# A change to a kernel

A Trainium2 kernel in raw Bass. Each change is traced through the code before it is run; then its result is given, and at the end why.

## The inputs

From the reference program:

~~~python
D_MODEL = 1024
BATCH = 1
SEQ = 256
DEPTH = 2
HEAD_DIM = 64
N_Q_HEADS = 8
N_KV_HEADS = 2
GQA_GROUP = N_Q_HEADS // N_KV_HEADS
ATTN_WIDTH = N_Q_HEADS * HEAD_DIM
KV_WIDTH = N_KV_HEADS * HEAD_DIM
QKV_COLS = ATTN_WIDTH + 2 * KV_WIDTH
CONV_WIDTH = D_MODEL - ATTN_WIDTH
IN_COLS = QKV_COLS + 3 * CONV_WIDTH
D_FF = 2752
BLOCK = 128
WINDOW = 128
N_BUCKETS = 32
MAX_DISTANCE = 128
GRID_W = 64
ROPE_THETA = 10000.0
SHORT_K = 3
HYENA_EMB = 33
HYENA_FILTER_WIDTH = 64
HYENA_MIN_DECAY = math.log(1e-2) / 0.3
HYENA_MAX_DECAY = math.log(1e-2) / 1.5
EPS = 1e-6
NEG_INF = -1e30
N_EVEN = (DEPTH + 1) // 2
N_ODD = DEPTH // 2
N_HEADS = D_MODEL // HEAD_DIM
A_HEADS = N_HEADS // 2
A_BRANCHES = ((128, 1), (512, 4), (2048, 16))
B_HEADS = N_HEADS - A_HEADS
B_Q_RANK = D_MODEL // 4
IDX_HEADS = 8
IDX_DIM = 32
TOPK_MAX = 256
C_HEADS = N_HEADS
C_KV_HEADS = C_HEADS // 8
C_WINDOW = 128
D_FF_2 = 2816
NUM_BUCKETS = 32
MAX_DISTANCE_2 = 2048
N_EVEN_2 = (DEPTH + 1) // 2
def setup_inputs(seed=0):
    out = dict(first_inputs(seed))
    for name, value in second_inputs(seed + 1).items():
        if name != "x":
            out[name + "_2"] = value
    return out
def setup_inputs(seed=0):
    import zlib
    import numpy as np
    out = dict(_drawn_inputs(seed))
    spreads = {}
    factors = {'rel_table': 2.869,
     'a_qk_g': 8.0,
     'a_sink': 8.0,
     'b_conv_b': 5.644,
     'c_qk_g': 8.0,
     'd_conv_b': 3.372,
     'd_f_b1': 3.349,
     'd_f_b2': 3.477,
     'd_f_b3': 3.146,
     'd_f_freq': 4.665,
     'final_g_2': 2.867,
     'hyb_cq_g_2': 4.24,
     'swa_sinks_2': 4.274}
    for name, (base, spread) in spreads.items():
        noise = np.random.default_rng([zlib.crc32(name.encode()), seed]).standard_normal(out[name].shape)
        drawn = base * np.exp(spread * noise) if base else spread * noise
        out[name] = __import__('jax').numpy.asarray(drawn.astype(out[name].dtype))
    for name, factor in factors.items():
        out[name] = (out[name] * factor).astype(out[name].dtype)
    return out
~~~

## The kernel

This version passes the check below. Parts that the changes do not touch are left out, as marked.

~~~python
import math
from contextlib import ExitStack
import numpy as np
import concourse.bass as bass
from concourse import mybir
F32 = mybir.dt.float32
BF16 = mybir.dt.bfloat16
ALU = mybir.AluOpType
ACT = mybir.ActivationFunctionType
AX = mybir.AxisListType
P = 128
D = 1024
KD = D // P
S = 256
TT = S // P
NFF = 22
# ... lines 17 to 20 left out
TAKEN = -3e38
SCALE = HD ** -0.5
IDX_SCALE = 32 ** -0.5 * 8 ** -0.5
# ... lines 24 to 27 left out
AHEAD = 2
LAG = 2
# ... lines 30 to 50 left out
STAGES = [("ffn", 66), ("ab", 26), ("ffn", 66), ("ffn", 66), ("cd", 26), ("ffn", 66),
          ("ffn", 66), ("hy", 33), ("ffn", 66), ("ffn", 66), ("sw", 18), ("ffn", 66)]
FIRST = []
# ... lines 54 to 57 left out
NT = _n
def spread(first, last, slots):
    blocks = [(g, k) for g in range(first, last) for k in range(KD)]
# ... lines 61 to 66 left out
    if kind in ("ab", "cd"):
# ... lines 68 to 74 left out
MIXERS = {
# ... lines 76 to 81 left out
def build(nc, stream, wmod, par, cst, cst0, xT, crow, out):
    scratch = nc.dram_tensor("bias_rows", (4, 16, 512), F32)
    with ExitStack() as ctx:
        def sb(name, shape, dt=F32):
            return ctx.enter_context(nc.sbuf_tensor(name, shape, dt))
        def sem(name):
            return ctx.enter_context(nc.semaphore(name))
# ... lines 89 to 94 left out
        ones = sb("ones", [P, P])
        x = sb("x", [P, KD, S])
        sq = sb("sq", [P, KD, S])
        proj = sb("proj", [P, 23, S])
        h_hi = sb("h_hi", [P, KD, S], BF16)
        h_lo = sb("h_lo", [P, KD, S], BF16)
        a_hi = sb("a_hi", [P, LAG + 1, S], BF16)
        a_lo = sb("a_lo", [P, LAG + 1, S], BF16)
        cq_hi = sb("cq_hi", [P, 2, S], BF16)
        cq_lo = sb("cq_lo", [P, 2, S], BF16)
        qb = sb("qb", [P, 4, S])
        biasT = sb("biasT", [P, 16, 384])
        par_s = sb("par_s", [P, PAR_W])
        cst_s = sb("cst_s", [P, CST_W])
# ... lines 109 to 116 stand in the diff
        nbias = sb("nbias", [P, 2, TT])
        den = sb("den", [P, 2, TT])
        esink = sb("esink", [P, 2, TT])
        KR = sb("KR", [P, TT, 512])
        KI = sb("KI", [P, TT, 512])
# ... lines 122 to 124 left out
        widx = sb("widx", [P, TT, 8])
        warmed = sb("warmed", [1, 1])
        eps_col = sb("eps_col", [P, 1])
        h = proj[:, 0:KD, :]
        oh_s = biasT[:].rearrange("p h c -> p (h c)")[:, 0:HOT]
        late_s = sq[:].rearrange("p k s -> p (k s)")[:, 0:CST0_W - HOT]
        wide = biasT[:].rearrange("p h c -> p (h c)")
        zc = qb
        neg_sink = sb("neg_sink", [P, 24])
        spare = proj[:].rearrange("p c s -> p (c s)")
        f_rows = wide[0:16, HOT:2 * HOT].rearrange("h (s j) -> h s j", s=4)
        f_taps = spare[:, 2816:4864].rearrange("p (d t c) -> p d t c", d=2, t=TT)
# ... lines 137 to 143 stand in the diff
        YN = wide[:, 5120:6144].rearrange("p (t c) -> p t c", t=TT)
        ytmp = prob[:].rearrange("p b t s -> p (b t s)").rearrange("p (t c) -> p t c", t=TT)
        relu = modw[:].rearrange("p k n -> p (k n)")[:, 0:2048].rearrange("p (r b s) -> p r b s", r=2, b=4)
        sqh = sq
        def fh(l):
# ... lines 149 to 151 left out
        acc = ctx.enter_context(nc.psum_tensor("acc", [P, 4 * 512], F32))
        pw = [ctx.enter_context(nc.psum_tensor(f"pw{i}", [P, 512], F32)) for i in range(LAG + 1)]
        pssq = ctx.enter_context(nc.psum_tensor("pssq", [P, 512], F32))
# ... lines 155 to 157 left out
        def pa(name, i=0, w=1, rows=P):
            o, _ = PAR_AT[name]
            return par_s[0:rows, o + i:o + i + w]
# ... lines 161 to 166 left out
        accv = acc[:].rearrange("p (k s) -> p k s", s=S)
        land_load = [sem(f"land_load{i}") for i in range(LAND)]
        hi_ready, lo_ready = sem("hi_ready"), sem("lo_ready")
        triple_used = sem("triple_used")
        mod_load = [sem(f"mod_load{i}") for i in range(MODR)]
        mod_used = sem("mod_used")
        cond_in = sem("cond_in")
        taps_out = sem("taps_out")
        sums_set = sem("sums_set")
        spectrum_ready = sem("spectrum_ready")
        decay_in = sem("decay_in")
        mod_done = sem("mod_done")
        par_in, rest_in, cst_in, cst0_in, x_in = sem("par_in"), sem("rest_in"), sem("cst_in"), sem("cst0_in"), sem("x_in")
        zeros_set = sem("zeros_set")
# ... lines 181 to 186 stand in the diff
        a_hi_ready, act_ready = sem("a_hi_ready"), sem("act_ready")
        x_updated, acc_done = sem("x_updated"), sem("acc_done")
        proj_mm, proj_evac = sem("proj_mm"), sem("proj_evac")
        mix_mm, mix_dve, mix_act = sem("mix_mm"), sem("mix_dve"), sem("mix_act")
        qk_ready, mask_ready = sem("qk_ready"), sem("mask_ready")
        scores_ready, nb_ready, exp_done, p_ready = sem("scores_ready"), sem("nb_ready"), sem("exp_done"), sem("p_ready")
        pT_ready, ptb_ready, pv_done, o_evac = sem("pT_ready"), sem("ptb_ready"), sem("pv_done"), sem("o_evac")
        dve_step = sem("dve_step")
        recip_ready, root_ready, ln_done = sem("recip_ready"), sem("root_ready"), sem("ln_done")
        out_saved = sem("out_saved")
        ffn_no, proj_no, head_no = {}, {}, {}
        nf = np_ = nh = 0
        for i, (kind, _) in enumerate(STAGES):
# ... lines 200 to 206 left out
        NSTAGE = len(STAGES)
        STAGE_OF = {kind: i for i, (kind, _) in enumerate(STAGES)}
        AFTER = [FIRST[i] + -(-blocks // 3) for i, (_, blocks) in enumerate(STAGES)]
        BIAS_IN = {"ab": 16, "hy": 48, "sw": 64}
        ROOT = {}
        for i, (kind, _) in enumerate(STAGES):
            ROOT["norm", i] = len(ROOT) + 1
            if kind == "cd":
                ROOT["filter"] = len(ROOT) + 1
# ... lines 216 to 221 stand in the diff
        @block.sync
        def _(sp):
            sp.dma_start(condb[:], bass.AP(crow.tensor, 0, [[0, P], [1, D]])).then_inc(cond_in, 16)
            def load_mod(g, k):
                if g * KD + k >= MODR:
                    sp.wait_ge(mod_used, g * KD + (k - MODR + 1))
                sp.dma_start(modw[:, k % MODR, :], wmod[g, k]).then_inc(mod_load[k % MODR], 16)
            def load_triple(t, slot):
                if t >= LAND:
                    sp.wait_ge(lo_ready, t * 3 - 3 * (LAND - 1))
                sp.dma_start(land[:, slot].rearrange("p b n -> p (b n)"), stream[t]).then_inc(land_load[slot], 16)
            for k in range(4):
                load_mod(0, k)
            sp.dma_start(x[:], xT).then_inc(x_in, 16)
            sp.dma_start(par_s[:, 0:PAR_FIRST], par[:, 0:PAR_FIRST]).then_inc(par_in, 16)
# ... lines 237 to 244 left out
            sp.dma_start(par_s[:, PAR_FIRST:PAR_W], par[:, PAR_FIRST:PAR_W]).then_inc(rest_in, 16)
            sp.dma_start(oh_s[0:33, :], cst0[0:33, 0:HOT]).then_inc(cst0_in, 16)
            for i, (kind, blocks) in enumerate(STAGES):
                mods = MOD_AT[i] if i in MOD_AT else []
                for n, t in enumerate(range(FIRST[i] + AHEAD, AFTER[i] + AHEAD)):
                    for g, k in mods[n] if n < len(mods) else []:
                        load_mod(g, k)
                    if t < NT:
                        load_triple(t, t % LAND)
                    if i == 0 and n == 1:
                        sp.dma_start(cst_s[:], cst).then_inc(cst_in, 16)
                    if i == 2 and n == 0:
                        sp.wait_ge(ssq_ready, 3)
                        sp.dma_start(late_s, cst0[:, HOT:CST0_W]).then_inc(decay_in, 16)
            sp.wait_ge(affine_ready, KD * (NSTAGE + 1))
            sp.dma_start(out, h).then_inc(out_saved, 16)
            sp.wait_ge(out_saved, 16)
        @block.gpsimd
        def _(pool):
            g = nc.gpsimd
            g.memset(eps_col[:], EPS)
            g.memset(ones[:], 1.0)
            g.memset(zeros[:], 0.0).then_inc(zeros_set, 1)
# ... lines 268 to 271 left out
            for sets, before in (([(0, 0, 8)], None), ([(1, 0, 8), (2, 8, 8)], "cd"), ([(3, 0, 16)], "hy")):
                if before is not None:
                    pool.wait_ge(scores_ready, head_no[STAGE_OF[before]] + len(MIXERS[before]["heads"]))
# ... lines 275 to 280 left out
        def _(pe):
            mm = nc.tensor.matmul
            def await_triple(t, blocks=3):
                pe.wait_ge(lo_ready, 3 * t + blocks)
            def product(o, lhs, rhs, start, stop):
                mm(o, lhs[0], rhs[0], start=start, stop=False, skip_group_check=True)
                mm(o, lhs[0], rhs[1], start=False, stop=False, skip_group_check=True)
                return mm(o, lhs[1], rhs[0], start=False, stop=stop, skip_group_check=True)
            def weights(t, b, i, j, n=P):
                return [r[:, t % RING, b, i * n + j.start:i * n + j.stop] for r in (ring_hi, ring_lo)]
            def hidden(k, j=slice(0, S)):
                return [h_hi[:, k, j], h_lo[:, k, j]]
# ... lines 293 to 311 left out
            def filter_spectrum():
                pe.wait_ge(sums_set, 2)
                mm(pw[2][:], ones[:], f_sq[:, 0, :], start=True, stop=True).then_inc(filt_mm, 1)
                spectrum(f_sum, f_dif).then_inc(filt_mm, 1)
            def spectrum(a, b):
                for c, src in enumerate((a, b)):
                    for jt in range(TT):
                        for tt in range(TT):
# ... lines 320 to 325 stand in the diff
                    m = mm(pssq[:, 0:S], ones[:], sq[:, k, :], start=(k == 0), stop=(k == KD - 1))
                m.then_inc(ssq_ready, 1)
            def ffn(i):
                f0, t0 = ffn_no[i] * NFF, FIRST[i]
                def up(j):
                    await_triple(t0 + j, 1)
                    if f0 + j > LAG:
# ... lines 333 to 343 stand in the diff
                    if k == 0:
                        pe.wait_ge(act_ready, f0 + j + 1)
                        await_triple(t0 + j, 3)
                    m = product(accv[:, k, :], weights(t0 + j, 2, k, slice(0, P)),
                                [a_hi[:, j % (LAG + 1), :], a_lo[:, j % (LAG + 1), :]],
                                start=(j == 0 and k % 2 == 0), stop=(j == NFF - 1))
                    if k == KD - 1:
                        m.then_inc(triple_used, 1)
                    return m
                for j in range(NFF):
                    if i == 2 and j in LAYER_AT:
# ... lines 355 to 361 stand in the diff
                    for j in range(NFF - LAG, NFF):
                        for k in (2 * b, 2 * b + 1):
                            m = down(j, k)
                    if b < 3:
                        m.then_inc(acc_done, 1)
            def project(i, kind):
                n0, m0 = proj_no[i], MIXERS[kind]
# ... lines 369 to 377 stand in the diff
                    if c in m0["values"]:
                        for tt in range(TT):
                            for k in range(KD):
                                m = product(bank[:, tt * P:(tt + 1) * P], hidden(k, slice(tt * P, (tt + 1) * P)),
                                            weights(t, c % 3, k, slice(0, P)), start=(tt == 0 and k == 0), stop=(k == KD - 1))
                                if tt == k == 0:
                                    first_of_next()
                    else:
                        for k in range(KD):
                            if c == 0:
                                pe.wait_ge(h_ready, KD * i + k + 1)
# ... lines 389 to 392 left out
                    m.then_inc(proj_mm, 1)
            def attention(i, kind):
                heads = MIXERS[kind]["heads"]
                pe.wait_ge(proj_evac, proj_no[i] + MIXERS[kind]["chunks"])
# ... lines 397 to 400 left out
                def scores(n):
                    qc, a, kc, vc, bias, masked, _, oc = heads[n]
                    g = head_no[i] + n
                    src = qb if masked else proj
# ... lines 405 to 431 left out
                def values(n):
# ... lines 433 to 438 left out
                    for kt in range(TT):
                        q0 = S - seen(kind, 0) if kt else 0
                        m = mm(acc[64 * a:64 * a + 64, o + q0:o + S], proj[:, vc, kt * P + 64 * a:kt * P + 64 * a + 64],
                               probT[:, g % 2, kt * S:(kt + 1) * S - q0], start=(kt == 0), stop=(kt == TT - 1),
                               skip_group_check=True)
# ... lines 444 to 465 left out
            def head_norms(step):
# ... lines 467 to 471 left out
                for c in range(5):
                    m = mm(accv[:, c, :], cs("blk"), sqh[:, c, :], start=(c % 2 == 0), stop=True, skip_group_check=True)
                    if c == 0:
                        m.then_inc(triple_used, 1)
                m.then_inc(mix_mm, 1)
            def long_conv():
# ... lines 478 to 483 left out
                pe.wait_ge(mix_act, 1)
                spectrum(ztok, ztok).then_inc(mix_mm, 1)
                pe.wait_ge(mix_dve, 5)
                for ct in range(4):
                    o = pw[ct // 2][:, (ct % 2) * S:(ct % 2 + 1) * S]
                    for n, (src, tab) in enumerate(((YR, "Ci"), (YN, "Si"))):
                        for jt in range(TT):
                            m = mm(o, src[:, jt, ct * P:(ct + 1) * P], cs(tab, jt * S, S),
                                   start=(n == jt == 0 and ct % 2 == 0), stop=(n == 1 and jt == TT - 1),
                                   skip_group_check=True)
                m.then_inc(mix_mm, 1)
            def indexer(i):
# ... lines 496 to 501 left out
                await_triple(t)
# ... lines 503 to 506 left out
                m.then_inc(triple_used, 1)
                await_triple(t + 1, 1)
# ... lines 509 to 512 left out
                for tt in range(TT):
                    for k in range(KD):
                        m = product(pssq[:, tt * 8:(tt + 1) * 8], hidden(k, slice(tt * P, (tt + 1) * P)),
                                    weights(t + 1, 0, k, slice(512, 520), 8), start=(k == 0 and tt == 0), stop=(k == KD - 1))
                m.then_inc(mix_mm, 1)
                for r in range(4):
                    tt, hc = r // 2, r % 2
                    pe.wait_ge(mix_act, 2 + r)
                    for b in range(4):
                        m = mm(acc[:, b * 512:b * 512 + S], proj[32 * b:32 * b + 32, 12 + hc, tt * P:(tt + 1) * P],
                               proj[32 * b:32 * b + 32, 22, :], start=True, stop=True)
                    m.then_inc(mix_mm, 1)
# ... lines 525 to 531 stand in the diff
                    continue
                if kind == "ab":
                    pe.wait_ge(cst_in, 16)
                    filter_start()
                if kind == "cd":
# ... lines 537 to 553 left out
        def _(act):
            fn = nc.scalar.activation
# ... lines 556 to 558 left out
            fn(condb[:], condb[:], ACT.Silu).then_inc(cond_done, 1)
            def bias_rows():
                act.wait_ge(rest_in, 16)
                for which, n in enumerate((8, 8, 8, 16)):
                    act.wait_ge(filt_mm, which + 1)
                    fn(f_rows[0:n, which, :], acc[0:n, which * 512:(which + 1) * 512], ACT.Copy, scale=8.0).then_inc(rows_ready, 1)
            def filter_layer(l):
                act.wait_ge(filt_dve, l + 1)
                fn(fh(l), ft(0), ACT.Sin).then_inc(filt_act, 1)
            def filter_squares():
                act.wait_ge(sums_set, 1)
                fn(f_sq, f_sq, ACT.Square).then_inc(filt_act, 1)
            def root(what, t):
                act.wait_ge(recip_ready, 6 if what == "filter" else what[1] + 1 + (what[1] > 4))
                fn(t, t, ACT.Sqrt).then_inc(root_ready, 1)
            def inverse_root(dst, src, scale, step):
                act.wait_ge(mix_mm, step)
                fn(dst, src, ACT.Ln, scale=scale, bias=eps_col[:, 0:1]).then_inc(ln_done, 1)
                inverse_roots.append(step)
                act.wait_ge(ln_done, len(inverse_roots))
                fn(dst, dst, ACT.Exp, scale=-0.5).then_inc(root_ready, 1)
            inverse_roots = []
            def warm(func):
                fn(warmed[:], ones[0:1, 0:1], func)
            def squares(n):
# ... lines 584 to 590 stand in the diff
                    root(("norm", n), rs[:])
                for k in range(KD if n < NSTAGE else 0):
                    act.wait_ge(affine_ready, KD * n + k + 1)
                    if n < 6:
                        ins = fn(h_hi[:, k, :], h[:, k, :], ACT.Identity, bias=modT[:, 3 * n, k:k + 1])
                    else:
                        ins = fn(h_hi[:, k, :], h[:, k, :], ACT.Copy)
                    ins.then_inc(h_hi_ready, 1)
                if n < NSTAGE and STAGES[n][0] in ("ffn", "sw"):
                    warm(ACT.Silu if STAGES[n][0] == "ffn" else ACT.Exp)
            def split_high(t):
                if t >= NT:
                    return
                act.wait_ge(land_load[t % LAND], 16 * (t // LAND + 1))
                if t >= RING:
                    act.wait_ge(triple_used, t - RING + 1)
# ... lines 607 to 617 stand in the diff
            for i, (kind, blocks) in enumerate(STAGES):
                norm(i)
                if i == 0:
                    split_high(1)
                if kind == "ab":
                    bias_rows()
                if kind == "ffn":
                    for j in range(NFF):
                        silu(ffn_no[i], j)
                        if i == 2 and j - 1 in LAYER_AT:
                            filter_layer(LAYER_AT.index(j - 1))
                            warm(ACT.Silu)
                        if i == 2 and j == TAP_AT[-1] + 2:
                            filter_squares()
                    continue
                for c in range(MIXERS[kind]["chunks"]):
                    if c % 3 == 0:
# ... lines 635 to 642 stand in the diff
                    act.wait_ge(mix_mm, 4)
                    fn(ztok.rearrange("p t c -> p (t c)"), acc[:, 0:1024], ACT.Copy).then_inc(mix_act, 1)
                if kind == "hy":
                    inverse_root(rs[:], accv[:, 0, :], 1.0 / 256, 7)
# ... lines 647 to 653 stand in the diff
                            act.wait_ge(mix_dve, 8 + r - 2)
                        fn(relu[:, r % 2], acc[:].rearrange("p (b s) -> p b s", b=4)[:, :, 0:S], ACT.Relu).then_inc(mix_act, 1)
                for t in range(FIRST[i] + c // 3 + AHEAD + 1, AFTER[i]):
                    split_high(t)
                heads = MIXERS[kind]["heads"]
                for n in range(len(heads) + 1):
                    g = head_no[i] + n
                    if n < len(heads):
# ... lines 662 to 665 left out
                        for tt in range(TT):
                            w = seen(kind, tt)
                            ins = fn(prob[:, g % 2, tt, 0:w], pw[g % 2][:, tt * S:tt * S + w], ACT.Exp, scale=SCALE,
                                     bias=nbias[:, g % 2, tt:tt + 1], accum_out=den[:, g % 2, tt:tt + 1])
                        if sink is not None:
                            ins = fn(esink[:, g % 2, :], nbias[:, g % 2, :], ACT.Exp, bias=sink_col(sink))
                        ins.then_inc(exp_done, 1)
                    if n >= 1:
# ... lines 674 to 678 left out
                        fn(probT[:, b, 0:w], acc[:, b * 512:b * 512 + w], ACT.Copy).then_inc(ptb_ready, 1)
                for t in range(AFTER[i], AFTER[i] + AHEAD):
                    split_high(t)
            norm(NSTAGE)
        @block.vector
        def _(dve):
            v = nc.vector
            steps = [0]
            def done(ins):
                steps[0] += 1
# ... lines 689 to 697 stand in the diff
            def filter_layer(l):
                dve.wait_ge(filt_mm, 5 + l)
                done(v.tensor_scalar(ft(0), pssq[0:64, 0:S], pa("fb", l, 1, 64), pa("ff", 0, 1, 64), ALU.add, ALU.mult))
                done(v.tensor_scalar(ft(1), ft(0), 1 / (2 * math.pi), MAGIC, ALU.mult, ALU.add))
                done(v.tensor_scalar(ft(1), ft(1), MAGIC, None, ALU.subtract))
                done(v.scalar_tensor_tensor(ft(2), ft(1), -TWO_PI_HI, ft(0), ALU.mult, ALU.add))
                done(v.scalar_tensor_tensor(ft(2), ft(1), -TWO_PI_LO, ft(2), ALU.mult, ALU.add))
                v.tensor_scalar(ft(0), ft(2), 3.1415925, -3.1415925, ALU.min, ALU.max).then_inc(filt_dve, 1)
            def filter_tap(n):
                dve.wait_ge(filt_mm, 8 + n)
                v.tensor_tensor(f_taps[:, n // 2, n % 2, :], pssq[:], c0("decay", (n % 2) * 512, 512), ALU.mult).then_inc(taps_out, 1)
            def filter_sums():
# ... lines 710 to 712 left out
                v.tensor_tensor(f_dif, f_taps[:, 1], f_taps[:, 0], ALU.subtract).then_inc(sums_set, 1)
            def filter_squares():
                dve.wait_ge(filt_act, 4)
                done(v.tensor_tensor(f_sq[:, 0:2, :], f_sq[:, 0:2, :], f_sq[:, 2:4, :], ALU.add))
                v.tensor_tensor(f_sq[:, 0, :], f_sq[:, 0, :], f_sq[:, 1, :], ALU.add).then_inc(sums_set, 1)
# ... lines 718 to 720 left out
            def filter_spectrum():
                dve.wait_ge(filt_mm, 13)
                for jt in range(TT):
                    v.tensor_tensor(KR[:, jt, :], acc[:, jt * 512:(jt + 1) * 512], norm_c, ALU.mult)
                    ins = v.tensor_tensor(KI[:, jt, :], acc[:, (2 + jt) * 512:(3 + jt) * 512], norm_c, ALU.mult)
                ins.then_inc(spectrum_ready, 1)
            def mod_block(g, k):
# ... lines 728 to 732 left out
                if k == KD - 1:
                    o = PAR_AT["bmod"][0]
                    dve.wait_ge(mod_used, g * KD + KD)
                    v.tensor_tensor(modT[:, g, :], macc[:, g % 2, :], par_s[:, o + g * KD:o + (g + 1) * KD],
                                    ALU.add).then_inc(mod_done, 1)
            def mods(i, n):
                for g, k in MOD_AT[i][n] if i in MOD_AT else []:
                    mod_block(g, k)
# ... lines 741 to 747 stand in the diff
                if n == 0:
                    dve.wait_ge(x_in, 16)
                    split_low(0)
                late = n and STAGES[n - 1][0] == "ffn"
                if late:
                    split_low(AFTER[n - 1] - 1 + AHEAD, blocks=(0,))
                if n:
                    root_of(n)
                else:
                    dve.wait_ge(root_ready, ROOT["norm", 0])
                for k in range(KD + 2):
                    if k < KD:
                        g = ada[:, 0, k:k + 1] if n < 6 else pa("ng2", (n - 6) * KD + k) if n < NSTAGE else pa("fg", k)
                        v.scalar_tensor_tensor(h[:, k, :], x[:, k, :], g, rs[:], ALU.mult, ALU.mult).then_inc(affine_ready, 1)
                    if k >= 2 and n < NSTAGE:
                        c = k - 2
                        dve.wait_ge(h_hi_ready, KD * n + c + 1)
                        if n < 6:
                            ins = v.scalar_tensor_tensor(h_lo[:, c, :], h[:, c, :], modT[:, 3 * n, c:c + 1], h_hi[:, c, :],
                                                         ALU.add, ALU.subtract)
                        else:
                            ins = v.tensor_tensor(h_lo[:, c, :], h[:, c, :], h_hi[:, c, :], ALU.subtract)
                        ins.then_inc(h_ready, 1)
                if late:
                    split_low(AFTER[n - 1] - 1 + AHEAD, blocks=(1, 2))
            def split_low(t, blocks=range(3)):
                if t >= NT:
                    return
                for b in blocks:
                    dve.wait_ge(hi_ready, 3 * t + b + 1)
                    v.tensor_tensor(ring_lo[:, t % RING, b, :], land[:, t % LAND, b, :], ring_hi[:, t % RING, b, :],
                                    ALU.subtract).then_inc(lo_ready, 1)
            def split_output(c, n):
                done(v.tensor_copy(h_hi[:, c:c + n, :], sq[:, c:c + n, :]))
                done(v.tensor_tensor(h_lo[:, c:c + n, :], sq[:, c:c + n, :], h_hi[:, c:c + n, :], ALU.subtract))
            def residual(i):
                if i < 6:
                    dve.wait_ge(mod_done, 3 * i + 3)
                    done(v.tensor_scalar(ada[:, 2, :], modT[:, 3 * i + 2, :], 1.0 if i % 3 == 1 else 0.5, None, ALU.mult))
                for k in range(KD):
                    if k % 2 == 0 and k < KD - 2:
# ... lines 789 to 803 stand in the diff
                        filter_layer(LAYER_AT.index(j))
                    if i == 2 and j in TAP_AT:
                        filter_tap(TAP_AT.index(j))
                    if i == 2 and j == TAP_AT[-1] + 1:
                        filter_sums()
                    if i == 2 and j == TAP_AT[-1] + 3:
# ... lines 810 to 816 stand in the diff
                gated(NFF - 1)
            def head_norms(i, kind, step):
                dve.wait_ge(proj_evac, proj_no[i] + 5)
                v.tensor_tensor(sqh[:, 0:5, :], proj[:, 0:5, :], proj[:, 0:5, :], ALU.mult).then_inc(mix_dve, 1)
                r = sqh[:, 0:5, :]
                dve.wait_ge(root_ready, ROOT[kind])
                g = "aqg" if kind == "ab" else "cqg"
                v.scalar_tensor_tensor(proj[:, 0:4, :], proj[:, 0:4, :], pa(g, 0), r[:, 0:4, :], ALU.mult, ALU.mult)
                return v.scalar_tensor_tensor(proj[:, 4, :], proj[:, 4, :], pa(g, 1), r[:, 4, :], ALU.mult, ALU.mult)
            def rope():
                dve.wait_ge(mix_mm, 3)
                for c in range(5):
                    v.tensor_tensor(sqh[:, c, :], accv[:, c, :], cs("sin"), ALU.mult)
                    ins = v.tensor_tensor(proj[:, c, :], proj[:, c, :], cs("cos"), ALU.mult)
                done(ins)
                v.tensor_tensor(proj[:, 0:5, :], proj[:, 0:5, :], sqh[:, 0:5, :], ALU.add).then_inc(qk_ready, 1)
            def short_conv(dst, src, w, b, n):
                for c in range(n):
                    ins = v.tensor_scalar(dst[:, c, :], src[:, c, :], pa(w, n + c), pa(b, c), ALU.mult, ALU.add)
                done(ins)
                for c in range(n):
                    ins = v.scalar_tensor_tensor(dst[:, c, 1:S], src[:, c, 0:S - 1], pa(w, c), dst[:, c, 1:S], ALU.mult, ALU.add)
                done(ins)
                for c in range(n):
                    ins = v.scalar_tensor_tensor(dst[:, c, 0:S - 1], src[:, c, 1:S], pa(w, 2 * n + c), dst[:, c, 0:S - 1],
                                                 ALU.mult, ALU.add)
                done(ins)
            def gated_conv(i):
                dve.wait_ge(proj_evac, proj_no[i] + 18)
# ... lines 846 to 849 left out
            def hyena(i):
                dve.wait_ge(proj_evac, proj_no[i] + 18)
                short_conv(ucv, proj[:, 6:18, :], "dcw", "dcb", 12)
                v.tensor_tensor(zc[:], ucv[:, 4:8, :], ucv[:, 8:12, :], ALU.mult).then_inc(mix_dve, 1)
# ... lines 854 to 861 left out
                v.tensor_tensor(YN, YN, ytmp, ALU.subtract).then_inc(mix_dve, 1)
                dve.wait_ge(mix_mm, 6)
                for c in range(4):
                    ins = v.scalar_tensor_tensor(sq[:, 4 + c, :], zc[:, c, :], pa("skip", c),
                                                 pw[c // 2][:, (c % 2) * S:(c % 2 + 1) * S], ALU.mult, ALU.add)
                ins.then_inc(qk_ready, 1)
# ... lines 868 to 870 left out
            def topk(i):
                dve.wait_ge(proj_evac, proj_no[i] + 14)
                v.tensor_tensor(sqh[:, 0:2, :], proj[:, 12:14, :], proj[:, 12:14, :], ALU.mult).then_inc(mix_dve, 1)
                dve.wait_ge(root_ready, ROOT["hy"])
                for k in range(2):
                    ins = v.scalar_tensor_tensor(sqh[:, k, :], proj[:, 12 + k, :], pa("hcq", k), rs[:], ALU.mult, ALU.mult)
# ... lines 877 to 880 left out
                for r in range(4):
                    tt, hc = r // 2, r % 2
                    dve.wait_ge(mix_act, 3 + r)
                    for b in range(4):
                        ins = v.scalar_tensor_tensor(msk[:, tt, :], relu[:, r % 2, b, :], widx[:, tt, 4 * hc + b:4 * hc + b + 1],
# ... lines 886 to 890 left out
                for n in range(TOPK // 8):
                    for tt in range(TT):
                        ins = v.max(top8[:, tt, :], msk[:, tt, :])
                    done(ins)
                    for tt in range(TT):
                        ins = v.match_replace(msk[:, tt, :], top8[:, tt, :], msk[:, tt, :], TAKEN)
                    done(ins)
                v.tensor_scalar(msk[:], msk[:], 0.5 * TAKEN, 8 * NEG, ALU.is_gt, ALU.mult).then_inc(mask_ready, 1)
            def attention(i, kind):
                heads = MIXERS[kind]["heads"]
                def row_max(n):
# ... lines 902 to 904 left out
                    if seen(kind, 0) == S:
                        ins = v.tensor_reduce(mx[:, b, :], pw[b][:].rearrange("p (t s) -> p t s", s=S), AX.X, ALU.max)
                    else:
                        for tt in range(TT):
                            ins = v.tensor_reduce(mx[:, b, tt:tt + 1], pw[b][:, tt * S:tt * S + seen(kind, tt)], AX.X, ALU.max)
                    done(ins)
                    if sink is None:
                        ins = v.tensor_scalar(nbias[:, b, :], mx[:, b, :], -SCALE, None, ALU.mult)
                    else:
                        ins = v.tensor_scalar(nbias[:, b, :], mx[:, b, :], -SCALE, neg_sink[:, sink:sink + 1], ALU.mult, ALU.min)
                    ins.then_inc(nb_ready, 1)
                def normalise(n):
# ... lines 917 to 922 left out
                    for tt in range(TT):
                        w = seen(kind, tt)
                        ins = v.tensor_scalar(prob[:, b, tt, 0:w], prob[:, b, tt, 0:w], den[:, b, tt:tt + 1], None, ALU.mult)
                    ins.then_inc(p_ready, 1)
                for n in range(len(heads) + 3):
# ... lines 928 to 932 left out
                    if m >= 1 and m % 2 == 1 and m < len(heads):
# ... lines 934 to 938 left out
                        v.tensor_tensor(h_lo[:, oc, :], acc[:, o:o + S], h_hi[:, oc, :], ALU.subtract).then_inc(o_evac, 1)
            dve.wait_ge(cond_done, 1)
            for g in range(MOD0):
                for k in range(KD):
# ... lines 943 to 945 left out
                    if (g, k) == (1, 3):
                        dve.wait_ge(ssq_ready, 1)
                        done(v.tensor_scalar(rs[:], pssq[:, 0:S], 1.0 / D, EPS, ALU.mult, ALU.add))
                        v.reciprocal(rs[:], rs[:]).then_inc(recip_ready, 1)
            for i, (kind, blocks) in enumerate(STAGES):
                norm(i)
                if kind == "ab":
                    sinks()
                if kind == "ffn":
                    if i == 0:
                        split_low(1)
# ... lines 957 to 963 stand in the diff
                            filter_spectrum()
                    if kind == "ab":
                        head_norms(i, kind, 1).then_inc(qk_ready, 1)
                        gated_conv(i)
# ... lines 968 to 1050 left out
    for name, src in (("aqg", "a_qk_g"), ("cqg", "c_qk_g")):
# ... lines 1052 to 1070 left out
def _stream(a):
    f = np.float32
    blocks = np.zeros((NT, 3, P, D), f)
# ... lines 1074 to 1077 left out
    def ffn(t, w1, w3, w2):
# ... lines 1079 to 1093 left out
    for i, (kind, _) in enumerate(STAGES):
# ... lines 1095 to 1100 left out
        if kind in ("ab", "cd"):
# ... lines 1102 to 1141 left out
~~~

## The check

Each version is built for the chip and then run in the instruction-level simulator with its race detector on. The run must end, and the outputs must be finite and agree with the reference within bounds. A version can fail by a data race, a semaphore race, a deadlock, NaN or inf, wrong values, a read of memory that it has not written, or a refusal by the build. The simulator fills memory that was never written with NaN and refuses most reads of bytes that still belong to an earlier tile.

## Change 1, to the kernel above

~~~diff
--- before.py
+++ after.py
@@ -109,8 +109,9 @@
         modT = sb("modT", [P, NMOD, KD])
         ada = sb("ada", [P, 3, KD])
         rs = sb("rs", [P, S])
-        sig = sb("sig", [P, 2, S])
-        act_in = sb("act_in", [P, 2, S])
+        gu = sb("gu", [P, 2, 2, S])
+        rsT = sb("rsT", [P, TT])
+        rsI = sb("rsI", [P, TT])
         prob = sb("prob", [P, 2, TT, S])
         probT = sb("probT", [P, 2, TT * S])
         mx = sb("mx", [P, 2, TT])
@@ -137,7 +138,8 @@
         f_sq = f_taps.rearrange("p d t c -> p (d t) c")
         f_sum = qb[:].rearrange("p k s -> p (k s)").rearrange("p (t c) -> p t c", t=TT)
         f_dif = prob[:].rearrange("p b t s -> p (b t s)").rearrange("p (t c) -> p t c", t=TT)
-        norm_c = sig[:].rearrange("p a s -> p (a s)")
+        sig, act_in = gu[:, :, 0, :], gu[:, :, 1, :]
+        norm_c = gu[:, 0].rearrange("p a s -> p (a s)")
         ucv = wide[:, 0:3072].rearrange("p (c s) -> p c s", s=S)
         ztok = wide[:, 3072:4096].rearrange("p (t c) -> p t c", t=TT)
         YR = wide[:, 4096:5120].rearrange("p (t c) -> p t c", t=TT)
@@ -181,6 +183,7 @@
         cond_done = sem("cond_done")
         filt_mm, filt_dve, filt_act = sem("filt_mm"), sem("filt_dve"), sem("filt_act")
         rows_ready, rows_saved, bias_in = sem("rows_ready"), sem("rows_saved"), sem("bias_in")
+        scaled, sum_ready, rsT_mm, rsT_ready = sem("scaled"), sem("sum_ready"), sem("rsT_mm"), sem("rsT_ready")
         sq_ready, ssq_ready = sem("sq_ready"), sem("ssq_ready")
         affine_ready, h_hi_ready, h_ready = sem("affine_ready"), sem("h_hi_ready"), sem("h_ready")
         gu_ready, silu_done, gated_ready = sem("gu_ready"), sem("silu_done"), sem("gated_ready")
@@ -216,6 +219,8 @@
             if kind in ("ab", "cd", "hy"):
                 ROOT[kind] = len(ROOT) + 1
         ROOT["norm", NSTAGE] = len(ROOT) + 1
+        def deferred(n):
+            return 6 <= n < NSTAGE
         def seen(kind, tt):
             return P if kind in ("hy", "sw") and tt == 0 else S
         block = ctx.enter_context(nc.Block())
@@ -320,6 +325,15 @@
                             m = mm(acc[:, (2 * c + jt) * 512:(2 * c + jt + 1) * 512],
                                    cs("CS"[c], tt * 256 + jt * P, P), src[:, tt, :], start=(tt == 0), stop=(tt == TT - 1))
                 return m
+            def sumsq_of_sum(n):
+                pe.wait_ge(sum_ready, n - 5)
+                mm(pssq[:, 0:S], ones[:], sq[:, 0, :], start=True, stop=True).then_inc(ssq_ready, 1)
+            def turn_root(n):
+                pe.wait_ge(root_ready, ROOT["norm", n])
+                for tt in range(TT):
+                    m = mm(pssq[:, tt:tt + 1], rs[0:1, tt * P:(tt + 1) * P], ones[0:1, 0:1], start=(tt == 0), stop=True,
+                           skip_group_check=True)
+                m.then_inc(rsT_mm, 1)
             def sumsq(n):
                 for k in range(KD):
                     pe.wait_ge(sq_ready, KD * n + k + 1)
@@ -333,11 +347,22 @@
                         pe.wait_ge(act_ready, f0 + j - LAG)
                     for b in range(2):
                         if b:
+                            if j == 1 and deferred(i):
+                                sumsq_of_sum(i)
                             await_triple(t0 + j, 2)
                         for k in range(KD):
                             if j == 0 and b == 0:
                                 pe.wait_ge(h_ready, KD * i + k + 1)
                             m = product(pw[j % (LAG + 1)][:, b * S:(b + 1) * S], weights(t0 + j, b, k, slice(0, P)), hidden(k),
+                                        start=(b == 0 and k == 0), stop=(k == KD - 1))
+                    m.then_inc(gu_ready, 1)
+                def up_first():
+                    for k in range(KD):
+                        pe.wait_ge(h_ready, KD * i + k + 1)
+                        for b in range(2):
+                            if k == 0:
+                                await_triple(t0, b + 1)
+                            m = product(pw[0][:, b * S:(b + 1) * S], weights(t0, b, k, slice(0, P)), hidden(k),
                                         start=(b == 0 and k == 0), stop=(k == KD - 1))
                     m.then_inc(gu_ready, 1)
                 def down(j, k):
@@ -355,7 +380,11 @@
                         filter_layer(LAYER_AT.index(j))
                     if i == 2 and j in TAP_AT:
                         filter_tap(TAP_AT.index(j))
-                    up(j)
+                    if j == 0 and deferred(i):
+                        pe.wait_ge(act_ready, f0)
+                        up_first()
+                    else:
+                        up(j)
                     for k in range(KD if j >= LAG else 0):
                         down(j - LAG, k)
                 for b in range(4):
@@ -369,9 +398,14 @@
                 for c in range(m0["chunks"]):
                     t = FIRST[i] + c // 3
                     await_triple(t, c % 3 + 1)
-                    if c >= 2:
-                        pe.wait_ge(proj_evac, n0 + c - 1)
-                    bank = pw[c % 2]
+                    banks = 3 if deferred(i) else 2
+                    if c >= banks:
+                        pe.wait_ge(proj_evac, n0 + c - banks + 1)
+                    bank = pw[c % banks]
+                    if c == 2 and deferred(i):
+                        sumsq_of_sum(i)
+                    if c == 3 and deferred(i):
+                        turn_root(i)
                     def first_of_next():
                         if c and c % 3 == 0:
                             m.then_inc(triple_used, 1)
@@ -525,7 +559,7 @@
             pe.wait_ge(zeros_set, 1)
             sumsq(0)
             for i, (kind, blocks) in enumerate(STAGES):
-                if i:
+                if i and not deferred(i):
                     sumsq(i)
                 if kind == "ffn":
                     ffn(i)
@@ -584,7 +618,25 @@
                 for k in range(KD):
                     act.wait_ge(x_updated if n else x_in, KD * (n - 1) + k + 1 if n else 16)
                     fn(sq[:, k, :], x[:, k, :], ACT.Square).then_inc(sq_ready, 1)
+            def norm_deferred(n):
+                kind = STAGES[n][0]
+                warm(ACT.Sqrt)
+                for k in range(KD):
+                    act.wait_ge(x_updated, KD * (n - 1) + k + 1)
+                    if k == 0 and STAGES[n - 1][0] != "ffn":
+                        act.wait_ge(triple_used, AFTER[n - 1])
+                    fn(h_hi[:, k, :], x[:, k, :], ACT.Copy, scale=pa("ng2", (n - 6) * KD + k)).then_inc(h_hi_ready, 1)
+                    if k % 2:
+                        for q in (k - 1, k):
+                            fn(sq[:, q, :], x[:, q, :], ACT.Square).then_inc(sq_ready, 1)
+                if kind == "ffn":
+                    split_high(FIRST[n] + AHEAD)
+                root(("norm", n), rs[:])
+                warm(ACT.Silu if kind == "ffn" else ACT.Exp)
             def norm(n):
+                if deferred(n):
+                    norm_deferred(n)
+                    return
                 if n:
                     warm(ACT.Sqrt)
                     squares(n)
@@ -607,11 +659,16 @@
                 for b in range(3):
                     fn(ring_hi[:, t % RING, b, :], land[:, t % LAND, b, :], ACT.Copy).then_inc(hi_ready, 1)
             def silu(f, j):
-                act.wait_ge(gu_ready, f * NFF + j + 1)
-                fn(sig[:, j % 2, :], pw[j % (LAG + 1)][:, 0:S], ACT.Silu).then_inc(silu_done, 1)
+                if deferred(i):
+                    act.wait_ge(scaled, (f - 4) * NFF + j + 1)
+                    fn(sig[:, j % 2, :], sig[:, j % 2, :], ACT.Silu).then_inc(silu_done, 1)
+                else:
+                    act.wait_ge(gu_ready, f * NFF + j + 1)
+                    fn(sig[:, j % 2, :], pw[j % (LAG + 1)][:, 0:S], ACT.Silu).then_inc(silu_done, 1)
                 act.wait_ge(gated_ready, f * NFF + j + 1)
                 fn(a_hi[:, j % (LAG + 1), :], act_in[:, j % 2, :], ACT.Copy).then_inc(a_hi_ready, 1)
-                split_high(FIRST[i] + j + AHEAD)
+                if j or not deferred(i):
+                    split_high(FIRST[i] + j + AHEAD)
             squares(0)
             root(("norm", 0), rs[:])
             split_high(0)
@@ -635,8 +692,9 @@
                         split_high(FIRST[i] + c // 3 + AHEAD)
                     if kind == "cd" and c == 7:
                         root("filter", norm_c)
-                    act.wait_ge(proj_mm, proj_no[i] + c + 1)
-                    fn(proj[:, c, :], pw[c % 2][:, 0:S], ACT.Copy).then_inc(proj_evac, 1)
+                    if not deferred(i):
+                        act.wait_ge(proj_mm, proj_no[i] + c + 1)
+                        fn(proj[:, c, :], pw[c % 2][:, 0:S], ACT.Copy).then_inc(proj_evac, 1)
                 if kind in ("ab", "cd"):
                     inverse_root(sqh[:, 0:5, :], accv[:, 0:5, :], 1.0 / HD, 1 if kind == "ab" else 2)
                 if kind == "cd":
@@ -647,7 +705,10 @@
                     act.wait_ge(mix_mm, 8)
                     fn(qb[:].rearrange("p c s -> p (c s)"), acc[:, 1024:2048], ACT.Copy)
                     fn(proj[:, 12:14, :].rearrange("p c s -> p (c s)"), acc[:, 0:512], ACT.Copy)
-                    fn(widx[:].rearrange("p t e -> p (t e)"), pssq[:, 0:16], ACT.Copy, scale=IDX_SCALE).then_inc(mix_act, 1)
+                    act.wait_ge(rsT_ready, 1)
+                    for tt in range(TT):
+                        ins = fn(widx[:, tt, :], pssq[:, tt * 8:(tt + 1) * 8], ACT.Copy, scale=rsI[:, tt:tt + 1])
+                    ins.then_inc(mix_act, 1)
                     for r in range(4):
                         act.wait_ge(mix_mm, 9 + r)
                         if r >= 2:
@@ -689,9 +750,11 @@
                 ins.then_inc(dve_step, 1)
                 dve.wait_ge(dve_step, steps[0])
             def rsqrt(what, dst, src, scale):
+                reciprocal(dst, src, scale)
+                dve.wait_ge(root_ready, ROOT[what])
+            def reciprocal(dst, src, scale):
                 done(v.tensor_scalar(dst, src, scale, EPS, ALU.mult, ALU.add))
                 v.reciprocal(dst, dst).then_inc(recip_ready, 1)
-                dve.wait_ge(root_ready, ROOT[what])
             def sinks():
                 dve.wait_ge(rest_in, 16)
                 done(v.tensor_scalar(neg_sink[:], par_s[:, PAR_AT["sinkA"][0]:PAR_AT["sinkA"][0] + 24], -1.0, None, ALU.mult))
@@ -741,7 +804,49 @@
             def root_of(n):
                 dve.wait_ge(ssq_ready, n + 1)
                 rsqrt(("norm", n), rs[:], pssq[:, 0:S], 1.0 / D)
+            def low_half(n, k):
+                dve.wait_ge(h_hi_ready, KD * n + k + 1)
+                v.scalar_tensor_tensor(h_lo[:, k, :], x[:, k, :], pa("ng2", (n - 6) * KD + k), h_hi[:, k, :],
+                                       ALU.mult, ALU.subtract).then_inc(h_ready, 1)
+            def norm_deferred(n):
+                kind, late = STAGES[n][0], STAGES[n - 1][0] == "ffn"
+                if late:
+                    split_low(AFTER[n - 1] - 1 + AHEAD, blocks=(0,))
+                dve.wait_ge(sq_ready, KD * n + KD)
+                done(v.tensor_tensor(sq[:, 0:4, :], sq[:, 0:4, :], sq[:, 4:8, :], ALU.add))
+                done(v.tensor_tensor(sq[:, 0:2, :], sq[:, 0:2, :], sq[:, 2:4, :], ALU.add))
+                v.tensor_tensor(sq[:, 0, :], sq[:, 0, :], sq[:, 1, :], ALU.add).then_inc(sum_ready, 1)
+                if late:
+                    split_low(AFTER[n - 1] - 1 + AHEAD, blocks=(1, 2))
+                if kind == "ffn":
+                    split_low(FIRST[n] + AHEAD, blocks=(0,))
+                dve.wait_ge(ssq_ready, n + 1)
+                reciprocal(rs[:], pssq[:, 0:S], 1.0 / D)
+                if kind == "ffn":
+                    split_low(FIRST[n] + AHEAD, blocks=(1, 2))
+                dve.wait_ge(root_ready, ROOT["norm", n])
+            def project_evac(i, kind):
+                n0, m0 = proj_no[i], MIXERS[kind]
+                for c in range(m0["chunks"]):
+                    if c % 3 == 0:
+                        split_low(FIRST[i] + c // 3 + AHEAD)
+                    if c == 3:
+                        dve.wait_ge(rsT_mm, 1 if kind == "hy" else 2)
+                        done(v.tensor_copy(rsT[:], pssq[:, 0:TT]))
+                        done(v.tensor_scalar(rsI[:], rsT[:], IDX_SCALE, None, ALU.mult))
+                        v.tensor_copy(rsT[:], rsT[:]).then_inc(rsT_ready, 1)
+                    dve.wait_ge(proj_mm, n0 + c + 1)
+                    if c in m0["values"]:
+                        for tt in range(TT):
+                            ins = v.tensor_scalar(proj[:, c, tt * P:(tt + 1) * P], pw[c % 3][:, tt * P:(tt + 1) * P],
+                                                  rsT[:, tt:tt + 1], None, ALU.mult)
+                    else:
+                        ins = v.tensor_tensor(proj[:, c, :], pw[c % 3][:, 0:S], rs[:], ALU.mult)
+                    ins.then_inc(proj_evac, 1)
             def norm(n):
+                if deferred(n):
+                    norm_deferred(n)
+                    return
                 if n < 6:
                     dve.wait_ge(mod_done, 3 * n + 2)
                     done(v.scalar_tensor_tensor(ada[:, 0, :], modT[:, 3 * n + 1, :], 1.0, pa("ng1", n * KD, KD), ALU.add, ALU.mult))
@@ -789,15 +894,34 @@
                         dve.wait_ge(acc_done, 3 * i + k // 2 + 1)
                     elif k == KD - 2:
                         dve.wait_ge(triple_used, AFTER[i])
-                    gate = ada[:, 2, k:k + 1] if i < 6 else (1.0 if i % 3 == 1 else 0.5)
+                    if i >= 6:
+                        if k % 2 == 0:
+                            v.scalar_tensor_tensor(x[:, k:k + 2, :], accv[:, k:k + 2, :], 1.0 if i % 3 == 1 else 0.5, x[:, k:k + 2, :],
+                                                   ALU.mult, ALU.add).then_inc(x_updated, 2)
+                            if k >= 2 and deferred(i + 1):
+                                low_half(i + 1, k - 2)
+                                low_half(i + 1, k - 1)
+                        continue
+                    gate = ada[:, 2, k:k + 1]
                     v.scalar_tensor_tensor(x[:, k, :], accv[:, k, :], gate, x[:, k, :], ALU.mult, ALU.add).then_inc(x_updated, 1)
+                    if k >= 3 and k % 2 and deferred(i + 1):
+                        low_half(i + 1, k - 3)
+                        low_half(i + 1, k - 2)
+                if deferred(i + 1):
+                    low_half(i + 1, KD - 2)
+                    low_half(i + 1, KD - 1)
             def ffn(i):
                 f0, t0 = ffn_no[i] * NFF, FIRST[i]
                 def gated(j):
+                    if deferred(i):
+                        dve.wait_ge(gu_ready, f0 + j + 1)
+                        v.tensor_tensor(gu[:, j % 2], pw[j % (LAG + 1)][:].rearrange("p (b s) -> p b s", b=2),
+                                        rs[:].unsqueeze(1).to_broadcast([P, 2, S]), ALU.mult).then_inc(scaled, 1)
                     dve.wait_ge(silu_done, f0 + j + 1)
                     if t0 + j > LAG:
                         dve.wait_ge(triple_used, t0 + j - LAG)
-                    v.tensor_tensor(act_in[:, j % 2, :], sig[:, j % 2, :], pw[j % (LAG + 1)][:, S:2 * S], ALU.mult).then_inc(gated_ready, 1)
+                    up_half = act_in[:, j % 2, :] if deferred(i) else pw[j % (LAG + 1)][:, S:2 * S]
+                    v.tensor_tensor(act_in[:, j % 2, :], sig[:, j % 2, :], up_half, ALU.mult).then_inc(gated_ready, 1)
                     dve.wait_ge(a_hi_ready, f0 + j + 1)
                     v.tensor_tensor(a_lo[:, j % (LAG + 1), :], act_in[:, j % 2, :], a_hi[:, j % (LAG + 1), :], ALU.subtract).then_inc(act_ready, 1)
                     if i == 2 and j in LAYER_AT:
@@ -810,7 +934,8 @@
                         filter_squares()
                     if j < NFF - 1:
                         mods(i, j)
-                        split_low(t0 + j + AHEAD)
+                        if j or not deferred(i):
+                            split_low(t0 + j + AHEAD)
                 gated(0)
                 for j in range(1, NFF - 1):
                     gated(j)
@@ -957,7 +1082,9 @@
                     ffn(i)
                 else:
                     early = -(-MIXERS[kind]["chunks"] // 3)
-                    for t in range(FIRST[i], FIRST[i] + early):
+                    if deferred(i):
+                        project_evac(i, kind)
+                    for t in range(FIRST[i], FIRST[i] + (0 if deferred(i) else early)):
                         split_low(t + AHEAD)
                         if kind == "cd" and t == FIRST[i]:
                             filter_norm()
~~~

### Trace

1. Hunks in order.
 - Allocation: `sig` and `act_in` become `gu[P,2,2,S]`; `rsT` and `rsI` are new.
 - Views: `sig`, `act_in`, and `norm_c = gu[:, 0]`.
 - Semaphores: `scaled`, `sum_ready`, `rsT_mm`, `rsT_ready`; `deferred(n)` is true for 6..11.
 - PE: `sumsq_of_sum` and `turn_root` on `pssq`; `up_first` on `pw[0]`; three `pw` banks in deferred projections; `sumsq` skipped for deferred stages.
 - ACT: `norm_deferred`, silu from `sig`, one split moved, no projection evacuation, `widx` scaled by `rsI`.
 - DVE: `reciprocal`, `low_half`, `norm_deferred`, `project_evac`, paired residual with `then_inc(x_updated, 2)`, scaling in `gated`, moved splits.

2. Space and views. The two old buffers held 2·256·4·2 = 4096 B per partition, as `gu` does; `rsT` and `rsI` add 16 B, so no sum is needed. `norm_c` is 512 contiguous floats, covering sig slot 0 and act_in slot 0. It is live in stage 4. The last slot 0 user of stage 3 is j=20, and DVE waited `a_hi_ready` for it before the j=20 low half. DVE's reads of `norm_c` precede its stage 5 work. Closed.

3. Residual into stage 6. Does `low_half` block on something behind it? For i=5, k=3 calls `low_half` 0 and 1; ACT needs only `x_updated` 42 for k=1, already issued. k=5 gives 2 and 3, k=7 gives 4 and 5, and the tail gives 6 and 7. For i=6 to 10, pairs at k=2,4,6 give 0..5, then the tail 6 and 7. Each stage makes eight `h_ready` increments, matching `KD * i + k + 1`. The increment of 2 covers both chunks of one instruction, and both ACT waits (odd and even counts) are met only after it completes. The pair at `accv[:, k:k+2]` is one 2 KiB bank, guarded by the wait at even k.

4. Overwriting `h_hi`/`h_lo` while PE reads them? After an ffn, `acc_done` follows the last `up`, and the Trainium skill's tensor engine page says MATMULs complete in program order. After a mixer the output products read them throughout; ACT therefore waits `triple_used, AFTER[n - 1]` at k=0, and `low_half` waits `h_hi_ready`. PE needs no DVE work behind `low_half` to reach that count. Closed.

5. Sum of squares. DVE waits `sq_ready` KD*n+8, folds with `done`, then signals `sum_ready`; stage 6 waits for 1, stage 11 for 6. Each stage still makes one `ssq_ready` increment, so n+1 holds. The all-ones matmul over the folded chunk gives the same total. `recip_ready` and `root_ready` each keep one increment per norm.

6. Deadlock in a deferred ffn, stage 6. ACT: h_hi, squares, `split_high(FIRST+2)`, `root`. DVE: low halves, block 0 of triple FIRST+1, folds, blocks 1 and 2, block 0 of FIRST+2, then `ssq_ready`. PE: `up_first` on triple FIRST, already split; then `up(1)` b=0 needing block 0 of FIRST+1; then the sum matmul. The FIRST+2 ACT split waits `triple_used` FIRST+3-RING. The value of RING is left out, but any ring of at least 3 puts that at or below FIRST, reached by stage 5. Its load waits `lo_ready` for triple FIRST+2-LAND, which for LAND≥2 is at most FIRST. No cycle. The skipped split at j=0 matches the moved one on both engines, so `hi_ready`/`lo_ready` stay in order.

7. `up_first` interleaves b within k on one bank. Only b=0,k=0 starts; b=1,k=0 finds cleared bits and overwrites, as the Trainium skill's PSUM page describes. `act_ready, f0` frees `pw[0]`, last used by j=21. After a mixer, the eight `h_ready` waits order it.

8. `gated`. Stage 6, j=0: DVE waits `gu_ready`, scales both halves into `gu[:,0]`, increments `scaled`. ffn number 4 gives ACT wait 1; j=21 gives 22; the next ffn's first gives 23. DVE's product waits `silu_done`, which follows `scaled`, so the in-place `act_in` read is ordered. Slot reuse at j=2 follows `a_hi_ready` for j=0. `pw[j%3]` is reused at j+3 after `act_ready` for j. The broadcast operand is [P,2,S] and only one tensor input is in PSUM, so it is legal.

9. Mixer projections, stages 7 and 10, both after an ffn. PE runs chunks 0 and 1 on `pw[0]`, `pw[1]`, sums at c=2, and needs no evacuation before that. DVE has split FIRST+1 before waiting `ssq_ready`. At c=3 PE waits one evacuation, and DVE reaches it after the root; the split of FIRST+2 at c=0 comes from ACT after `root`. `turn_root` then needs only `root_ready`. For c=6, `proj_evac` n0+4 is DVE's c=3 evacuation. Split counts by c%3 equal `early`: ten chunks would give four triples. Closed.

10. `turn_root`: lhsT [1,128] of `rs`, rhs [1,1] of one, output [128,1] per tt; column 1 overwrites after the first start. Every partition of `rs` holds the same row, so partition 0 is enough. DVE finished reading `pssq` before `root_ready`; it reads the columns after `rsT_mm` 1 or 2.

11. Does DVE read `rsT` stale after `v.tensor_copy(rsT[:], rsT[:])`? The VectorE page warns that DRAIN does not make same-engine reads safe. The copy has no DVE wait, but c=3's later evacuation increments `proj_evac`, PE's chunk 6 waits n0+4, and DVE at c=6 waits its `proj_mm`. Value chunks at c≥6 are thus ordered. MIXERS is left out; ten chunks ending in one value chunk fit the 18 blocks of `sw`. The copy also rewrites identical bytes.

12. Values. Chunks 12 and 13 are now scaled by `rs` before the query norm, as before. `rs` is overwritten by `inverse_root` only after `mix_mm` 7, which follows `topk`, issued after the whole `project_evac`. `widx` alone comes unscaled from hidden, and gets `rsI = IDX_SCALE·rsT` per token on partitions, after `rsT_ready`. Is a Copy with a pointer scale legal? The ScalarE page gives scale as an immediate or a [128,1] operand. `ng2` in `par_s` is covered by ACT's `rest_in` wait in stage 1.

13. Remaining `sq` and `pssq` reuse: `topk` writes `sqh[:,0:2]` after DVE waited `ssq_ready`; the indexer writes `pssq` after `mix_dve`, later than DVE's column read. Stage 12 keeps the old norm.

14. No fault survives. The riskiest access is the `rsT` scalar read in value chunks, closed by `pe.wait_ge(proj_evac, n0 + c - banks + 1)` together with the `proj_mm` wait. Residual doubt lies in the omitted tables and the builder's view of increment 2. The forecast is a pass.

Verdict before the run: it passes the check (chance of passing: 82 in 100).

### Result

The version deadlocked.

~~~text
DeadlockException: Deadlock detected!
simulate(): machine quiescent with 5 timeline(s) still parked — deadlock:
  Core 0: SP is stuck at I-765 (DMACopy, kernel.py:265): affine_ready (Sem135) is 56 and must be >= 104. Everything found on this core that adds to it has run; DVE I-25067 (TensorScalarPtr, kernel.py:866) is the last in program order.
  Core 0: ACT is stuck at I-25074 (EventSemaphore, just after kernel.py:607): barrier_Pool_Activation_PE_DVE_SP_release (Sem97) is 0 and must be >= 1. PL I-25083 (EventSemaphore) would add 4, but comes 1 instruction after I-25082, where PL is stuck.
  Core 0: PE is stuck at I-25076 (EventSemaphore, just after kernel.py:340): barrier_Pool_Activation_PE_DVE_SP_release (Sem97) is 0 and must be >= 1. PL I-25083 (EventSemaphore) would add 4, but comes 1 instruction after I-25082, where PL is stuck.
  Core 0: DVE is stuck at I-25078 (EventSemaphore, just after kernel.py:866): barrier_Pool_Activation_PE_DVE_SP_release (Sem97) is 0 and must be >= 1. PL I-25083 (EventSemaphore) would add 4, but comes 1 instruction after I-25082, where PL is stuck.
  Core 0: PL is stuck at I-25082 (EventSemaphore, just after kernel.py:281): barrier_Pool_Activation_PE_DVE_SP_gather (Sem96) is 3 and must be >= 4. SP I-25079 (Drain, just after kernel.py:265) would add 1, but comes 2 instructions after I-765, where SP is stuck.
~~~

## Trying a fix

SP is stuck before the output DMA: `affine_ready` is 56 and must be at least 104. The other four engines have run their bodies and stand at the closing barrier, waiting for SP. `sp.wait_ge(affine_ready, KD * (NSTAGE + 1))` asks for 8 * 13 = 104, eight increments for each of 13 norms. The change's early return in DVE's `norm`, `if deferred(n): norm_deferred(n)`, skips the increments for norms 6 to 11, and `low_half` signals only `h_ready`. Norms 0 to 5 and 12 leave 7 * 8 = 56. The wait must count only norms that write `h`. Lowering the target is right: deferred stages have no affine step to signal. ACT's printed `affine_ready` waits serve norms 0 to 5 only and stay right.

~~~diff
--- before.py
+++ after.py
@@ -262,5 +262,5 @@
                         sp.wait_ge(ssq_ready, 3)
                         sp.dma_start(late_s, cst0[:, HOT:CST0_W]).then_inc(decay_in, 16)
-            sp.wait_ge(affine_ready, KD * (NSTAGE + 1))
+            sp.wait_ge(affine_ready, KD * sum(not deferred(n) for n in range(NSTAGE + 1)))
             sp.dma_start(out, h).then_inc(out_saved, 16)
             sp.wait_ge(out_saved, 16)
~~~

The new target is 8 * 7 = 56, which norm 12 reaches only with its last write of `h`, so the output DMA still waits for all eight chunks. `deferred` is defined before the sync block, and no other count moves. The message shows the other engines past their work, so another deadlock is unlikely. The values were not compared in that run, and a wrong scale in the deferred stages could still show; a pass is more likely. Chance of passing: 88 in 100.

The patched version passed the check.

The pass confirms that 56 was the right total and that the check finds no second fault behind the deadlock; the patched version was not run on a chip. The patch cures the fault: the store still waits for the last of the final norm's writes of `h`, with no order added and nothing of the change given up. The printed code shows no other place to mend.

## Why change 1 failed

A wait for at least a count can end only if the increments that the code issues reach its target, and it guards an access only if the target takes in the last increment that the access needs; the kernel's own arithmetic decides both. Before the change every norm ran the loop that signals `affine_ready`, so `NSTAGE + 1` was a true count of them. A chip would hang too, since the wait can never be met: the Trainium skill's page on debugging hangs lists unsatisfiable semaphore waits as a cause.

The trace in hindsight. No step visited `sp.wait_ge(affine_ready, KD * (NSTAGE + 1))`. Step 13 came nearest and closed with "Stage 12 keeps the old norm". That is true of the norm's body, but `affine_ready` is cumulative over all stages, so the stages before it move its total.

Step 5 recounted `ssq_ready`, `recip_ready` and `root_ready`, and step 3 recounted `h_ready`, but the counter that the early `return` takes from six norms was left out. Listing what the bypassed body of `norm` increments, then the waits on each name in every engine's program, leads straight to SP's wait before the output DMA.

Step 14's "No fault survives" therefore does not hold. The counts of `scaled` in step 8 and of `proj_evac` in step 9 agree with the code.

To carry over. When a change makes some stages bypass a routine, list each semaphore that the skipped body increments and recount every cumulative wait on it across all engines, the final wait before the output DMA included.
